# A change to a kernel

A Trainium2 kernel in raw Bass. Each change is traced through the code before it is run; then its result is given, and at the end why.

## The inputs

From the reference program:

~~~python
D_MODEL = 1024
BATCH = 1
SEQ = 128
DEPTH = 2
DEC_BATCH = 1
DEC_SEQ = 512
PAST_LEN = 128
GRID_W = 64
HEAD_DIM = 64
FNET_GROUPS = 8
FNET_GROUP_DIM = 64
FNET_WIDTH = FNET_GROUPS * FNET_GROUP_DIM
CONV_WIDTH = 512
CONV_K = 31
ATTN_HEADS = 8
ATTN_KV_HEADS = 2
ATTN_GROUP = ATTN_HEADS // ATTN_KV_HEADS
ATTN_Q = ATTN_HEADS * HEAD_DIM
ATTN_KV = ATTN_KV_HEADS * HEAD_DIM
WIN_HEADS = 8
WIN_KV_HEADS = 2
WIN_GROUP = WIN_HEADS // WIN_KV_HEADS
WIN_Q = WIN_HEADS * HEAD_DIM
WIN_KV = WIN_KV_HEADS * HEAD_DIM
WINDOW = 128
Q_BLOCK = 128
ROPE_THETA = 10000.0
N_BRANCH = 4
IN_SIZES = (FNET_WIDTH, 2 * CONV_WIDTH, ATTN_Q, ATTN_KV, ATTN_KV, WIN_Q, WIN_KV, WIN_KV, N_BRANCH * D_MODEL)
IN_COLS = sum(IN_SIZES)
N_KEYS = 128
N_EXPERTS = N_KEYS * N_KEYS
PEER_HEADS = 8
PEER_QDIM = 256
PEER_HALF = PEER_QDIM // 2
PEER_TOPK = 16
PEER_CHUNK = 128
EPS = 1e-6
NEG_INF = -1e30
kernel_name = "hybrid_diffusion_prefix_peer_step"
~~~

The reference program's inputs, by name, type and shape:

~~~text
x_prompt: float32 [1, 128, 1024]
x_sample: float32 [1, 512, 1024]
cache_attn_k: float32 [1, 2, 128, 2, 64]
cache_attn_v: float32 [1, 2, 128, 2, 64]
cache_win_k: float32 [1, 2, 128, 2, 64]
cache_win_v: float32 [1, 2, 128, 2, 64]
c: float32 [1, 1024]
c_ctx: float32 [1024]
norm1_g: float32 [2, 1024]
norm2_g: float32 [2, 1024]
w_ada: float32 [2, 1024, 6144]
b_ada: float32 [2, 6144]
w_in: float32 [2, 1024, 7168]
b_gate: float32 [2, 4, 1024]
w_fourier_out: float32 [2, 512, 1024]
conv_dw: float32 [2, 31, 512]
conv_b: float32 [2, 512]
conv_ln_g: float32 [2, 512]
conv_ln_b: float32 [2, 512]
w_conv_out: float32 [2, 512, 1024]
q_norm_g: float32 [2, 64]
k_norm_g: float32 [2, 64]
w_attn_out: float32 [2, 512, 1024]
win_sink: float32 [2, 8]
w_win_out: float32 [2, 512, 1024]
w_out: float32 [2, 1024, 1024]
w_peer_q: float32 [2, 1024, 2048]
peer_subkeys: float32 [2, 2, 128, 128]
peer_u: float32 [2, 16384, 1024]
peer_v: float32 [2, 16384, 1024]
final_norm_g: float32 [1024]
~~~

## The kernel

This version passes the check below. Parts that the changes do not touch are left out, as marked.

~~~python
from contextlib import ExitStack
import numpy as np
import concourse.bass as bass
from concourse import mybir
F32 = mybir.dt.float32
I32 = mybir.dt.int32
U32 = mybir.dt.uint32
ALU = mybir.AluOpType
ACT = mybir.ActivationFunctionType
AX = mybir.AxisListType
P = 128
D = 1024
DEPTH = 2
KD = D // P
# ... lines 15 to 34 left out
N_MOD, N_CP, N_QP, N_MG, N_OP, N_PQ = 24, 4, 8, 32, 4, 8
AHEAD = 8
AT_CP = 0
AT_QP = AT_CP + N_CP
AT_MD = AT_QP + N_QP
AT_MG = AT_MD + N_MOD
AT_OP = AT_MG + N_MG
AT_PQ = AT_OP + N_OP
BLOCKS = AT_PQ + N_PQ
# ... lines 44 to 62 stand in the diff
SLOT_W = 2048
MG_W = 12 * P
CHUNKS = ((0, 1), (2, 3, 4))
WIDTH = tuple(len(c) * P for c in CHUNKS)
CHUNK = [c for c, tiles in enumerate(CHUNKS) for t in tiles]
PLACE = [tiles.index(t) * P for tiles in CHUNKS for t in tiles]
SPLIT = WIDTH[0]
# ... lines 70 to 73 left out
MG_GROUPS = [(AT_MERGE + 3 * (s // 2) + s % 2, AT_MERGE + 3 * ((s + 1) // 2) + (s + 1) % 2) for s in range(N_MG)]
# ... lines 75 to 86 left out
def groups():
    plan = [(2, 2)] * AT_MERGE + [(2, 1), (2, 1), (2, 0)] * (N_MG // 2) + [(2, 1)] * (AT_END - AT_OUT)
# ... lines 89 to 98 left out
PE_AT = {n: i for i, n in enumerate(PE_SLOTS)}
DVE_AT = {n: i for i, n in enumerate(DVE_SLOTS)}
# ... lines 101 to 104 left out
OPENED = {(t, p): sum(map(len, OPENS[:t])) + i + 1 for t in range(TILES) for i, p in enumerate(OPENS[t])}
# ... lines 106 to 119 left out
    homes, before, opened, free, last, fresh = [], [], [], list(FIRST), {}, dict(FIRST)
# ... lines 121 to 130 left out
        last[s] = n
# ... lines 132 to 138 left out
ROWS_0 = 4
# ... lines 140 to 147 left out
        self.sem, self.per, self.first = sem, per, first
    def at(self, layer, n):
        return layer * self.per + (n + self.first)
# ... lines 151 to 165 left out
def program(nc, ws, cst, tabs, masks, ppd, cvec, rowd, fing, skd, kcd, vcd, tables, xin,
            y_out, nk_out):
    with ExitStack() as ctx:
        def sb(name, shape, dt=F32):
            return ctx.enter_context(nc.sbuf_tensor(name, shape, dt))
# ... lines 171 to 173 left out
        H = sb("H", [P, KD * TOK])
        hTc = [H[:, 0:KD * SPLIT].rearrange("p (k n) -> p k n", k=KD), H[:, KD * SPLIT:].rearrange("p (k n) -> p k n", k=KD)]
        A = sb("A", [P, 2560 + 1792 + 6400])
        Fin = A[:, 0:2560].rearrange("p (t n) -> p t n", t=TILES)
        V = A[:, 2560:4352].rearrange("p (b n) -> p b n", b=7)
        TM = A[:, 4352:10752].rearrange("p (t n) -> p t n", t=TILES)
        M = sb("M", [P, TILES * D])
        convh = M[:, 0:CJ * CPAD].rearrange("p (j n) -> p j n", j=CJ)
        SQ = M[:, 0:CJ * SPAN].rearrange("p (j n) -> p j n", j=CJ)
        G = M[:, 2880:4160].rearrange("p (c n) -> p c n", c=2)
# ... lines 184 to 196 stand in the diff
                return W[:, n % WS * MG_W:(n % WS + 1) * MG_W]
            return W[:, n % WS * SLOT_W:(n % WS + 1) * SLOT_W] if n % WS < 3 else B2[:, 0:SLOT_W]
        XS = [B[:, 0:1024], B[:, 1024:2048]]
        JX = B[:, 3584:4608]
        XSc = [[A[:, 4352:5376], A[:, 5376:6400]], [B2[:, 2048:3072], B2[:, 3072:4096]]]
        JXc = [XA[:, 2048:3072], B2[:, 4096:5120]]
        AR = B[:, 2048:2048 + 2 * 256]
        AM = M[:, 3328:3584]
        R = sb("R", [P, 5376])
        ring = [B1[:, 0:2048], H[:, 0:2048], W[:, 6144:8192], W[:, 0:2048], W[:, 2048:4096], W[:, 4096:6144], B1[:, 2048:4096],
                A[:, 0:2048], A[:, 2048:4096], B2[:, 0:2048], H[:, 2048:4096], B2[:, 2048:4096], B2[:, 4096:6144],
                R[:, 1024:3072], A[:, 6912:8960]]
        CS = R[:, 0:4096].rearrange("p (c t n) -> p c t n", c=2, t=4)
        C1, S1 = R[:, 4096:4224], R[:, 4224:4352]
        Pb = [R[:, 768:1408], XA[:, 0:512]]
        PT = [A[:, 0:2560].rearrange("p (i c n) -> p i c n", i=5, c=4), XA[:, 512:2560].rearrange("p (i c n) -> p i c n", i=4, c=4)]
        qT = R[:, 1408:2432].rearrange("p (y n) -> p y n", y=2)
        kTa = R[:, 2432:3200]
        kTw = R[:, 3200:4096]
        nrm = [R[:, 4400 + i * 50:4450 + i * 50] for i in range(3)]
        g1c = [[A[:, 0:1024], A[:, 1024:2048]], [None, R[:, 2048:3072]]]
        g2c = [R[:, 1024:2048], R[:, 3072:4096]]
        rows_at = [g1c[0][0], g1c[0][0], g1c[0][1], g1c[0][1], g2c[0], g2c[0], g1c[1][1], g1c[1][1], g2c[1], g2c[1]]
# ... lines 220 to 228 stand in the diff
        acc = A[:, 4352:5376]
        wgt = A[:, 6640:6896]
        gdiag = [T[:, 0:512], M[:, 2560:3072]]
# ... lines 232 to 235 left out
        io = sb("io", [P, 2 * TOPK + DEPTH])
        pp = sb("pp", [P, DEPTH, PPW])
        cT = sb("cT", [P, KD, 32])
        row = sb("row", [P, DEPTH, 2 * HD + HEADS])
        nsink = sb("nsink", [P, HEADS])
        skT = sb("skT", [P, 2, P])
        bgh = sb("bgh", [P, DEPTH, 32])
        adaT = sb("adaT", [P, 48, 2])
        aff = sb("aff", [P, 2, 4, KD])
        s1 = sb("s1", [P, 4 * TILES])
# ... lines 246 to 251 stand in the diff
        w_used = sig("w_used")
        c_pad = sig("c_pad")
        silu_c = sig("silu_c")
# ... lines 255 to 283 left out
        ln_o = sig("ln_o", 1)
# ... lines 285 to 306 left out
        mg_g = sig("mg_g", 2 * N_MG)
        mg_sg = sig("mg_sg", 2 * N_MG)
        mg_ev = sig("mg_ev", 2 * N_MG, 2)
# ... lines 310 to 335 left out
        block = ctx.enter_context(nc.Block())
        @block.sync
        def _(sp):
            for dst, src in ((x[:, :, :], xin.rearrange("(t p) n -> p t n", p=P)),
                             (cs[:, :, :], cst[:, 0:512].rearrange("p (c n) -> p c n", c=4)),
                             (rope[:, :, :, :], cst[:, 512:1024].rearrange("p (c t n) -> p c t n", c=2, t=4)),
                             (io[:, :], cst[:, 1024:1024 + 2 * TOPK + DEPTH]),
                             (pp[:, :, :], ppd.rearrange("p (l n) -> p l n", l=DEPTH)),
                             (cT[:, :, 0:2], cvec.rearrange("p (k s) -> p k s", k=KD)),
                             (row[:, :, :], rowd.partition_broadcast(P))):
                sp.dma_start(dst, src).then_inc(cst_in.sem, 16)
            for n in range(AHEAD):
                if n >= WS:
                    sp.wait_ge(w_used.sem, n + 1)
                sp.dma_start(home(n), ws[n * P:(n + 1) * P, :]).then_inc(w_in[n % WS].sem, 16)
            for l in range(0, DEPTH):
                sp.wait_ge(layer_done.sem, layer_done.at(l, 0))
                if l:
                    sp.dma_start(y_out[2 * P:, :].rearrange("(t p) n -> p t n", p=P), x[:, 2:5, :]).then_inc(x_out.sem, 16)
                def load(n):
                    if n == BLOCKS:
                        sp.wait_ge(pe_used.sem, pe_used.at(l, PE_AT[LAST_LENT] + 1))
                    sp.wait_ge(w_used.sem, used(l, BLOCKS) if n in range(BLOCKS, BLOCKS + WS) else
# ... lines 359 to 371 stand in the diff
                sp.dma_start(M[:, 2048:2560], masks[:, :]).then_inc(kv_in.sem, 16)
                sp.dma_start(kTa[:, 4 * P:5 * P], kcd[2 * l * P:(2 * l + 1) * P, :]).then_inc(kv_in.sem, 16)
                sp.dma_start(kTw[:, 6 * P:7 * P], kcd[(2 * l + 1) * P:(2 * l + 2) * P, :]).then_inc(kv_in.sem, 16)
                sp.dma_start(V[:, 6, :], vcd[bass.ds(l * P, P), :]).then_inc(kv_in.sem, 16)
# ... lines 376 to 382 stand in the diff
                for n in range(BLOCKS + 6, LOADS):
                    load(n)
            sp.wait_ge(layer_done.sem, DEPTH + 1)
            sp.dma_start(R[:, 0:D], fing.partition_broadcast(P)).then_inc(f_g.sem, 16)
            sp.wait_ge(f_y.sem, TILES)
            sp.dma_start(y_out.rearrange("(t p) n -> p t n", p=P), h2).then_inc(out_done.sem, 16)
            sp.wait_ge(out_done.sem, 16)
            sp.wait_ge(nk_done.sem, 64 * DEPTH)
        @block.gpsimd
        def _(pool):
            for l in range(0, DEPTH):
# ... lines 394 to 398 left out
                for n in range(TILES * SLOTS):
# ... lines 400 to 404 left out
                    elif b in DVE_AT:
                        pool.wait_ge(dve_used.sem, dve_used.at(l, DVE_AT[b] + 1))
                    elif OPENED_BY[n] == "queries0":
                        pool.wait_ge(pq_s.sem, pq_s.at(l, UNITS))
                    elif OPENED_BY[n] == "queries1":
                        pool.wait_ge(pq_s.sem, pq_s.at(l, 2 * UNITS))
                    elif OPENED_BY[n] == "attention":
                        pool.wait_ge(a_on.sem, a_on.at(l, 4 * TILES))
                    elif OPENED_BY[n] == "norm1":
                        pool.wait_ge(n_ht.sem, n_ht.at(l, 2 * TILES))
                    elif OPENED_BY[n] in KEYS_OF:
                        pool.wait_ge(ei_ok.sem, ei_ok.at(l, (KEYS_OF[OPENED_BY[n]] + 1) * PH))
                    pool.indirect_dma_start(
                        out=ring[s], out_offset=None, in_=tables[:, :],
                        in_offset=bass.IndirectOffsetOnAxis(ap=EI[:, n:n + 1], axis=0),
                    ).then_inc(got[s].sem, 16)
# ... lines 421 to 427 stand in the diff
                    pe.wait_ge(n_ht.sem, n_ht.at(l, free + 1))
                for k in range(KD):
                    last = pe.transpose(ps[:, bk + k // 4, (k % 4) * P:(k % 4 + 1) * P], xs[:, k * P:(k + 1) * P], ident)
                last.then_inc(n_tp.sem, 1)
            def experts(l, q):
                g = GROUPS[q]
                bk = 6 - (g.tile % 2) * 2
# ... lines 435 to 438 left out
                for n in g.pe:
                    v_row = ring[HOME[n]][:, D:ROW]
                    pe.wait_ge(diag_ok.sem, diag_ok.at(l, PE_AT[n] + 1))
                    for c in range(2):
                        mm = pe.matmul(ps[:, bk + c, :], diag[PE_AT[n] % DIAGS], v_row[:, c * 512:(c + 1) * 512],
# ... lines 444 to 459 stand in the diff
                n = AT_OP + c * AGAIN + part
                bk, w, t = i % 2 * 2, home(n), CHUNKS[c][i]
# ... lines 462 to 465 left out
                for k in range(KD):
                    last = pe.matmul(ps[:, bk + part // 2, (part % 2) * 256:(part % 2 + 1) * 256], mTc[c][:, k, i * P:(i + 1) * P],
# ... lines 468 to 470 left out
                elif part == 3:
                    last.then_inc(op_ps.sem, 1)
            def row_transposes(l, c, i):
                bk, t = i % 2 * 2, CHUNKS[c][i]
# ... lines 475 to 479 left out
                for k in range(KD):
                    last = pe.transpose(ps[:, bk + k // 4, (k % 4) * P:(k % 4 + 1) * P], hTc[c][:, k, i * P:(i + 1) * P], ident)
                last.then_inc(h2_ps.sem, 1)
            def queries(l, c, hp):
                n = AT_PQ + c * AGAIN + hp // 2
                w = home(n)
                if hp % 2 == 0:
                    arrived(l, n)
                for k in range(KD):
                    o = k * 256 + hp % 2 * P
                    last = pe.matmul(ps[:, hp % 2, 0:WIDTH[c]], w[:, o:o + P], hTc[c][:, k, :], start=(k == 0), stop=(k == KD - 1))
                last.then_inc(w_used.sem if hp % 2 else pq_ps.sem, 1)
            def key_scores(l, c, hp):
                pe.wait_ge(pq_q.sem, pq_q.at(l, c * UNITS + hp + 1))
                pe.wait_ge(pq_s.sem, pq_s.at(l, c * UNITS + hp - 1))
                for i in range(len(CHUNKS[c])):
                    last = pe.matmul(ps[:, 2 + hp % 2, i * P:(i + 1) * P], QSc[c][hp % 2][:, i * P:(i + 1) * P], skT[:, hp % 2, :],
                                     start=True, stop=True)
                last.then_inc(pq_sp.sem, 1)
            pe.sem_inc(w_used.sem, WS)
# ... lines 500 to 502 left out
            for l in range(0, DEPTH):
                pe.wait_ge(layer_done.sem, layer_done.at(l, 0))
                def modulation(q):
                    for s0 in (0, 2):
                        for s in (s0, s0 + 1):
                            pe.wait_ge(w_in[s].sem, (q + 1) * 16)
                        for k in range(KD):
                            for s in (s0, s0 + 1):
                                last = pe.matmul(psm[32 * s:32 * s + 32, q * 256:q * 256 + 256], cT[:, k, :],
                                                 home(q * WS + s)[:, k * 256:(k + 1) * 256], start=(k == 0), stop=(k == KD - 1))
# ... lines 513 to 519 left out
                def vector_products(j):
                    for s in range(WS):
                        arrived(l, AT_MD + j * WS + s)
                    pe.wait_ge(md_ok.sem, md_ok.at(l, j))
# ... lines 524 to 530 stand in the diff
                    pe.wait_ge(md_ar.sem, md_ar.at(l, j + 1))
                    for m in range(2):
                        last = pe.transpose(ps[:, 7, 256 + m * P:256 + (m + 1) * P], AM[:, m * P:(m + 1) * P], ident)
# ... lines 534 to 548 left out
                for j in range(CJ):
                    arrived(l, AT_CP + j)
                    pe.wait_ge(cp_ev.sem, cp_ev.at(l, j + 1 - 2))
                    bk = (j % 2) * 4
                    for c in range(2):
                        for bank in range(2):
                            for k in range(KD):
                                last = pe.matmul(ps[:, bk + 2 * c + bank, 0:WIDTH[bank]],
                                                 home(AT_CP + j)[:, k * 256 + c * P:k * 256 + c * P + P], hTc[bank][:, k, :],
# ... lines 558 to 560 left out
                for q in range(0, N_QP // WS):
                    for s in range(WS):
                        arrived(l, AT_QP + q * WS + s)
                        for t in range(TILES):
                            g = s * TILES + t
                            pe.wait_ge(qp_ev.sem, qp_ev.at(l, q * WS * TILES + g + 1 - 4))
                            for k in range(KD):
                                last = pe.matmul(ps[:, g % 4, 0:256], hTc[CHUNK[t]][:, k, PLACE[t]:PLACE[t] + P],
                                                 home(AT_QP + q * WS + s)[:, k * 256:(k + 1) * 256], start=(k == 0), stop=(k == KD - 1))
# ... lines 570 to 610 left out
                def values(n, t, g, y):
# ... lines 612 to 615 left out
                    for i in range(nb):
                        block = 0 if t is None else (1, 2, 3, 4, 6)[i] if not y else t + i if i < 3 else 6
# ... lines 618 to 622 left out
                def attention(n, t):
# ... lines 624 to 635 left out
                    if (n, -1) in MOD_AT[l]:
                        vector_products(MOD_AT[l][(n, -1)])
# ... lines 638 to 641 left out
                    def scores(p):
# ... lines 643 to 649 left out
                        elif not y:
# ... lines 651 to 667 left out
                    for p in range(UNITS + 1):
# ... lines 669 to 678 left out
                        if p in (8, 16):
                            values(n, t, p // 8 - 1, 0)
                        if p == 9:
# ... lines 682 to 687 stand in the diff
                            vector_transposes(MOD_TP[l][(n, p)])
                attention(0, None)
                pe.wait_ge(kv_in.sem, kv_in.at(l, 64))
                pe.wait_ge(pads.sem, pads.at(l, 2))
                attention(1, 0)
                values(1, 0, 1, 1)
                def gate_rows(i):
                    pe.wait_ge(rw_dg.sem, rw_dg.at(l, i + 1))
# ... lines 696 to 707 stand in the diff
                        out_part(l, 0, i, part)
                for i, t in enumerate(CHUNKS[0]):
# ... lines 710 to 720 left out
                pe.wait_ge(rw_ev.sem, rw_ev.at(l, ROWS_0))
                pe.wait_ge(md_ok.sem, md_ok.at(l, len(MODS[l])))
# ... lines 723 to 726 left out
                for s in range(N_MG):
                    mix_gates(l, 1, s)
                    if s + ROWS_0 < len(GATE_ROWS):
                        gate_rows(s + ROWS_0)
                    mix_branch(l, 1, s)
# ... lines 732 to 738 left out
                for i, t in enumerate(CHUNKS[1]):
# ... lines 740 to 745 left out
                for hp in range(UNITS):
# ... lines 747 to 749 left out
                    if hp in KEY_GROUPS:
                        experts(l, AT_KEYS + KEY_GROUPS.index(hp) - 1)
# ... lines 752 to 754 left out
        @block.scalar
        def _(act):
# ... lines 757 to 759 left out
            def modulate(l, t, at, kind, bk):
                act.wait_ge(n_tp.sem, n_tp.at(l, at + 1))
                for k in range(KD):
                    last = act.activation(hTc[CHUNK[t]][:, k, PLACE[t]:PLACE[t] + P], ps[:, bk + k // 4, (k % 4) * P:(k % 4 + 1) * P],
                                          ACT.Identity, bias=aff[:, min(t, 1), 2 * kind + 1, k:k + 1],
# ... lines 765 to 774 stand in the diff
                act.wait_ge(h2_ps.sem, h2_ps.at(l, t + 1))
                if c:
                    act.wait_ge(ei_ok.sem, ei_ok.at(l, 2 * PH))
                act.copy(h2[:, t, :].rearrange("p (b n) -> p b n", b=2), ps[:, i % 2 * 2:i % 2 * 2 + 2, :]).then_inc(h2_ev.sem, 1)
            def score_copy(l, c, hp):
# ... lines 780 to 783 left out
                for i, t in enumerate(CHUNKS[c]):
                    last = act.copy(KS[t][:, o:o + P], ps[:, 2 + hp % 2, i * P:(i + 1) * P])
                last.then_inc(pq_s.sem, 1)
            def query_copy(l, c, hp):
                if hp % 2:
                    act.wait_ge(w_used.sem, used(l, AT_PQ + c * AGAIN + hp // 2 + 1))
# ... lines 790 to 793 left out
                act.copy(QSc[c][hp % 2][:, 0:WIDTH[c]], ps[:, hp % 2, 0:WIDTH[c]]).then_inc(pq_q.sem, 1)
# ... lines 795 to 818 left out
            for l in range(0, DEPTH):
# ... lines 820 to 826 left out
                for j in range(CJ):
                    act.wait_ge(w_used.sem, used(l, AT_CP + j + 1))
                    act.wait_ge(cp_ev.sem, cp_ev.at(l, j - 1))
                    bk = (j % 2) * 4 + 2
                    act.activation(G[:, j % 2, 0:SPLIT], ps[:, bk, 0:SPLIT], ACT.Sigmoid)
                    act.activation(G[:, j % 2, SPLIT:TOK], ps[:, bk + 1, 0:TOK - SPLIT], ACT.Sigmoid).then_inc(cp_sg.sem, 1)
                act.wait_ge(pads.sem, pads.at(l, 1))
                for c in range(N_QP):
                    for t in range(TILES):
# ... lines 836 to 838 left out
                        else:
                            act.wait_ge(w_used.sem, used(l, AT_QP + c + 1))
# ... lines 841 to 856 left out
                for j in range(CJ):
# ... lines 858 to 872 left out
                    act.copy(BRc[1][:, 0, j, :], ps[:, 1, 0:TOK - SPLIT]).then_inc(fo_o.sem, 1)
                act.wait_ge(ln_n.sem, ln_n.at(l, 1))
                for j in range(CJ):
                    gap = 2 * PAD
                    act.activation(BRc[0][:, 1, j, 0:P], YC[:, j, 0:P], ACT.Silu, bias=par("lb", j), scale=par("lg", j))
                    act.activation(BRc[0][:, 1, j, P:SPLIT], YC[:, j, P + gap:SPLIT + gap], ACT.Silu,
                                   bias=par("lb", j), scale=par("lg", j))
                    last = act.activation(BRc[1][:, 1, j, :], YC[:, j, SPLIT + gap:SPAN], ACT.Silu,
                                          bias=par("lb", j), scale=par("lg", j))
                last.then_inc(ln_o.sem, 1)
# ... lines 883 to 888 left out
                def outputs(n, g, y):
                    o = PLACE[n]
                    act.wait_ge(a_o.sem, a_o.at(l, 4 * n + 2 * g + y + 1))
                    act.copy(BRc[CHUNK[n]][:, 2 + y, 2 * g:2 * g + 2, o:o + P],
                             ps[:, 5, 0:2 * P].rearrange("p (j n) -> p j n", n=P)).then_inc(a_on.sem, 1)
                def attention(n, t):
# ... lines 895 to 904 left out
                    def exps(p):
# ... lines 906 to 910 left out
                        if nb == 5:
                            src = ps[:, 0:2, 0:HALF]
                            dst = Pb[0].rearrange("p (i n) -> p i n", i=2)
                        else:
                            src, dst = ps[:, 2 * y, 0:nb * P], Pb[y][:, 0:nb * P]
                        if y:
                            u = 2 * i + s
                            act.activation(sm[:, 3, 1:2], nsink[:, u:u + 1], ACT.Exp, bias=sm[:, 1, 1:2], scale=-1.0)
                        act.activation(dst, src, ACT.Exp, bias=sm[:, 1, y:y + 1], scale=SCALE,
# ... lines 920 to 929 left out
                    for p in range(UNITS + 1):
# ... lines 931 to 940 left out
                        if (n, p) in MOD_OUT[l]:
                            j = MOD_OUT[l][(n, p)]
                            act.wait_ge(w_used.sem, used(l, AT_MD + (j + 1) * WS))
# ... lines 944 to 949 stand in the diff
                attention(1, 0)
                outputs(1, 1, 0)
                outputs(1, 1, 1)
                def gate_rows(i):
                    act.wait_ge(rw_ps.sem, rw_ps.at(l, i + 1))
# ... lines 955 to 964 stand in the diff
                for i in range(len(CHUNKS[0])):
                    row_copy(l, 0, i)
                for hp in range(UNITS):
# ... lines 968 to 975 left out
                for s in range(N_MG):
                    sigmoid(l, 1, s)
                    if s + ROWS_0 < len(GATE_ROWS):
                        gate_rows(s + ROWS_0)
# ... lines 980 to 984 left out
                for i, t in enumerate(CHUNKS[1]):
# ... lines 986 to 990 left out
                for hp in range(UNITS):
# ... lines 992 to 994 left out
                    if hp in KEY_GROUPS:
                        experts(l, AT_KEYS + KEY_GROUPS.index(hp))
# ... lines 997 to 1001 left out
        @block.vector
        def _(v):
            def square_sum(t, to):
                return v.scalar_tensor_tensor(out=to, in0=x[:, t, :], scalar=1.0, in1=x[:, t, :], op0=ALU.mult, op1=ALU.mult,
                                              accum_out=s1[:, 2 * TILES + t:2 * TILES + t + 1])
            def means(ssq):
                v.drain()
                v.tensor_scalar(out=s1[:, 0:TILES], in0=s1[:, 2 * TILES:3 * TILES], scalar1=1.0 / D, scalar2=EPS,
                                op0=ALU.mult, op1=ALU.add).then_inc(ssq.sem, 1)
# ... lines 1011 to 1014 left out
            def normed(l, t, xs, free):
                if free is not None:
                    v.wait_ge(n_tp.sem, n_tp.at(l, free + 1))
                v.tensor_scalar(out=xs, in0=x[:, t, :], scalar1=s1[:, 3 * TILES + t:3 * TILES + t + 1], scalar2=None,
                                op0=ALU.mult).then_inc(n_xs.sem, 1)
# ... lines 1020 to 1022 left out
            v.sem_inc(mg_ev.sem, 2)
# ... lines 1024 to 1029 left out
            for l in range(0, DEPTH):
# ... lines 1031 to 1045 left out
                def modulation():
                    v.wait_ge(w_used.sem, WS + AHEAD)
# ... lines 1048 to 1087 left out
                for j in range(CJ):
                    v.wait_ge(cp_sg.sem, cp_sg.at(l, j + 1))
                    bk = (j % 2) * 4
# ... lines 1091 to 1094 left out
                    v.tensor_tensor(out=convh[:, j, gap + SPLIT:gap + TOK], in0=ps[:, bk + 1, 0:TOK - SPLIT],
                                    in1=G[:, j % 2, SPLIT:TOK], op=ALU.mult).then_inc(cp_ev.sem, 1)
# ... lines 1097 to 1156 left out
                v.tensor_scalar(out=RSTD.rearrange("p (b n) -> p b n", b=2), in0=ps[:, 2:4, 0:h], scalar1=EPS, scalar2=None,
                                op0=ALU.add).then_inc(ln_v.sem, 1)
# ... lines 1159 to 1161 left out
                for j in range(CJ):
                    last = v.tensor_tensor(out=YC[:, j, :], in0=YC[:, j, :], in1=RSTD, op=ALU.mult)
                last.then_inc(ln_n.sem, 1)
                def attention(n, t):
# ... lines 1166 to 1172 left out
                    def maxima(p):
# ... lines 1174 to 1181 left out
                        if not y:
                            last = v.tensor_scalar(out=sm[:, 1, 0:1], in0=sm[:, 0, 0:1], scalar1=-SCALE, scalar2=None, op0=ALU.mult)
                        else:
                            last = v.tensor_scalar(out=sm[:, 1, 1:2], in0=sm[:, 0, 1:2], scalar1=-SCALE,
                                                   scalar2=nsink[:, u:u + 1], op0=ALU.mult, op1=ALU.min)
                        last.then_inc(a_m.sem, 1)
                    def inverse(p):
# ... lines 1189 to 1191 left out
                        if y:
                            v.tensor_tensor(out=sm[:, 5, 1:2], in0=total, in1=sm[:, 3, 1:2], op=ALU.add)
# ... lines 1194 to 1198 left out
                        v.tensor_scalar(out=probs, in0=probs, scalar1=sm[:, 4, y:y + 1], scalar2=None, op0=ALU.mult)\
                            .then_inc(a_p.sem, 1)
                    for p in range(UNITS + 1):
# ... lines 1202 to 1205 left out
                                inverse(p)
                                weighed(q0 + 1 + p)
                        else:
                            if p:
# ... lines 1210 to 1215 stand in the diff
                    gate, side, half = GATE_ROWS[i]
                    if i:
                        v.wait_ge(rw_ps.sem, rw_ps.at(l, i))
                    j0 = (2 + 3 * gate) * KD + half * 4
                    v.tensor_tensor(out=gdiag[i >= ROWS_0].rearrange("p (j n) -> p j n", j=4),
                                    in0=ident.unsqueeze(1).broadcast_to([P, 4, P]),
# ... lines 1222 to 1239 stand in the diff
                    if t == CHUNKS[c][-1]:
                        v.wait_ge(w_used.sem, used(l, AT_PQ + c * AGAIN))
                    else:
                        v.wait_ge(op_ps.sem, op_ps.at(l, t + 1 - c))
                    v.tensor_tensor(out=to.rearrange("p (b n) -> p b n", b=2), in0=ps[:, bk:bk + 2, :],
                                    in1=g1c[c][min(t, 1)].rearrange("p (b n) -> p b n", b=2), op=ALU.mult).then_inc(op_x.sem, 1)
                    v.drain()
                    v.tensor_tensor(out=x[:, t, :], in0=x[:, t, :], in1=to, op=ALU.add)
                    v.drain()
                    square_sum(t, to)
# ... lines 1250 to 1272 left out
                def pair_tops(w, t, h):
                    v.tensor_copy(w.sf, w.si)
                    v.tensor_tensor(out=w.cand.rearrange("p (a b) -> p a b", a=TOPK),
                                    in0=w.sv[:, 0, :].unsqueeze(2).broadcast_to([P, TOPK, TOPK]),
                                    in1=w.sv[:, 1, :].unsqueeze(1).broadcast_to([P, TOPK, TOPK]), op=ALU.add)
# ... lines 1278 to 1292 left out
                def numbers(w, t, h):
                    v.tensor_tensor(out=w.EQ, in0=w.EQ, in1=w.sf.unsqueeze(2).broadcast_to(full), op=ALU.mult)
# ... lines 1295 to 1315 left out
                def gates(g):
# ... lines 1317 to 1320 left out
                    v.tensor_reduce(out=total, in_=e3, axis=AX.X, op=ALU.add)
# ... lines 1322 to 1324 left out
                    v.tensor_tensor(out=e3, in0=e3, in1=inverse.unsqueeze(2).broadcast_to([P, heads, TOPK]), op=ALU.mult)
                    v.drain()
                def weights(q):
# ... lines 1328 to 1330 left out
                    v.tensor_tensor(out=wgt[:, c:c + w], in0=gel[:, c:c + w], in1=GT[:, n:n + w], op=ALU.mult)
                    v.drain().then_inc(wgt_ok.sem, 1)
                def sums(q):
                    g = GROUPS[q]
                    for n in g.dve:
                        v_row, o = ring[HOME[n]][:, D:ROW], n % (2 * SLOTS)
                        if n in DVE_FIRST:
                            last = v.tensor_scalar(out=acc, in0=v_row, scalar1=wgt[:, o:o + 1], scalar2=None, op0=ALU.mult)
                        else:
                            v.wait_ge(dve_used.sem, dve_used.at(l, DVE_AT[n]))
                            last = v.scalar_tensor_tensor(out=acc, in0=v_row, scalar=wgt[:, o:o + 1], in1=acc, op0=ALU.mult,
                                                          op1=ALU.add)
                        last.then_inc(dve_used.sem, 1)
                def residual(t):
# ... lines 1345 to 1348 left out
                    v.tensor_tensor(out=a2, in0=a2, in1=ps[:, 6 - (t % 2) * 2:8 - (t % 2) * 2, :], op=ALU.add)
                    v.drain()
                    v.tensor_tensor(out=acc, in0=acc, in1=g2c[min(t, 1)], op=ALU.mult)
                    v.drain()
                    xt = x[:, t, :]
                    v.tensor_tensor(out=xt, in0=xt, in1=acc, op=ALU.add)
# ... lines 1355 to 1368 left out
                def experts(q):
                    products(q)
                    weighed(q)
# ... lines 1372 to 1381 stand in the diff
                v.wait_ge(nk_done.sem, nk_done.at(l, 64))
                means(n_ssq)
                inverse_roots(n_sq, n_sq.at(l, 2))
                for i, t in enumerate(CHUNKS[0]):
# ... lines 1386 to 1395 left out
                gate_diagonals(ROWS_0)
                for s in range(N_MG):
                    if s:
                        mix(1, s - 1)
                    for q in range(*MG_GROUPS[s]):
                        experts(q)
                    if s + ROWS_0 + 1 < len(GATE_ROWS):
                        gate_diagonals(s + ROWS_0 + 1)
                mix(1, N_MG - 1)
# ... lines 1405 to 1419 left out
                for hp in range(UNITS):
                    if hp in KEY_GROUPS:
                        experts(AT_KEYS + KEY_GROUPS.index(hp))
# ... lines 1423 to 1441 left out
            for t in range(TILES):
                v.scalar_tensor_tensor(out=h2[:, t, :], in0=x[:, t, :], scalar=s1[:, 3 * TILES + t:3 * TILES + t + 1],
                                       in1=R[:, 0:D], op0=ALU.mult, op1=ALU.mult).then_inc(f_y.sem, 1)
# ... lines 1445 to 1473 left out
def kernel(**inp):
# ... lines 1475 to 1477 left out
    def cols(w, width=256):
        d, k, n = w.shape
        return w.reshape(d, k // P, P, n // width, width).transpose(0, 3, 2, 1, 4).reshape(d, n // width, P, -1)
    w_in = g["w_in"]
    f, c_a, c_g, aq, ak, av, wq, wk, wv, gl = np.split(
        w_in, np.cumsum([512, 512, 512, 512, 128, 128, 512, 128, 128]), axis=2)
# ... lines 1484 to 1493 left out
    ws = np.concatenate([cols(g["w_ada"]), cols(conv), cols(aq), cols(wq), cols(np.concatenate([ak, wk, av, wv], 2)), cols(f),
# ... lines 1495 to 1519 left out
~~~

## The check

Each version is built for the chip and then run in the instruction-level simulator with its race detector on. The run must end, and the outputs must be finite and agree with the reference within bounds. A version can fail by a data race, a semaphore race, a deadlock, NaN or inf, wrong values, a read of memory that it has not written, or a refusal by the build. The simulator fills memory that was never written with NaN and refuses most reads of bytes that still belong to an earlier tile.

## Change 1, to the kernel above

~~~diff
--- before.py
+++ after.py
@@ -44,19 +44,39 @@
 AGAIN = BLOCKS - AT_MG
 LOADS = BLOCKS + AGAIN
 WS = 4
+BESIDE = 13
+STEPS_TO = (0, 2, 5, 7, 9, 11)
+def order(l):
+    vectors = len(MODS[l])
+    loads = list(range(AT_MD))
+    for j in range(vectors):
+        loads += range(AT_MG + (STEPS_TO[j - 1] if j else 0), AT_MG + STEPS_TO[j])
+        loads += range(AT_MD + j * WS, AT_MD + (j + 1) * WS)
+    return loads + list(range(AT_MG + STEPS_TO[vectors - 1], LOADS))
 def nth(l, n):
-    return AHEAD + l * LOADS + n - (AHEAD if l == DEPTH - 1 and n >= AT_MG else 0)
+    return AHEAD + l * LOADS + PLACES[l][n]
+def slot(l, n):
+    return nth(l, n) % WS
 def used(l, n):
-    return WS + nth(l, n)
+    return WS + nth(l, n - 1) + 1
 def ws_block(l, n):
     if n < AT_MD:
         return l * BLOCKS + N_MOD + n
     if n < AT_MG:
         m = n - AT_MD
         return l * BLOCKS + AHEAD + m if m < N_MOD - AHEAD else (l + 1) * BLOCKS + m - (N_MOD - AHEAD)
+    if n < AT_MG + N_MG:
+        j, b = merge_part(0, n - AT_MG)
+        return l * BLOCKS + AT_MG + 4 * j + b
     return l * BLOCKS + n - (AGAIN if n >= BLOCKS else 0)
+def merge_part(c, s):
+    if c:
+        return s // 4, s % 4
+    return (s % KD, s // KD) if s < 2 * KD else ((s - 2 * KD) // 2, 2 + s % 2)
 MODS = [[(l, q) for q in range(2, 6)] + [(l + 1, q) for q in range(2) if l + 1 < DEPTH] for l in range(DEPTH)]
-MOD_AT = [{(None, -1): 0, (0, 4): 1, (0, 10): 2, (1, -1): 3, (1, 4): 4, (1, 9): 5}, {(None, -1): 0, (0, 5): 1, (1, -1): 2, (1, 6): 3}]
+PLACES = [{n: i for i, n in enumerate(order(l))} for l in range(DEPTH)]
+MOD_AT = [{(None, -1): 0, (0, 4): 1, (0, 11): 2, (1, 0): 3, (1, 5): 4, (1, 10): 5}, {(None, -1): 0, (0, 4): 1, (0, 11): 2, (1, 0): 3}]
+STEP_AT = {(n, p): s for s, (n, p) in enumerate([(0, p) for p in (0, 2, 5, 7, 9, 12, 14)] + [(1, p) for p in (1, 3, 6, 8, 11, 13)])}
 MOD_OUT = [{(n or 0, p + 1): j for (n, p), j in at.items()} for at in MOD_AT]
 MOD_TP = [{(n or 0, p + 2): j for (n, p), j in at.items()} for at in MOD_AT]
 MOD_ADD = [{(n or 0, p + 3): j for (n, p), j in at.items()} for at in MOD_AT]
@@ -184,13 +204,15 @@
         RSTD = M[:, 4192:4192 + SPAN]
         XA = x[:, 2:5, :].rearrange("p t n -> p (t n)")
         MK = M[:, 2048:2560].rearrange("p (a n) -> p a n", a=4)
-        mTc = [XA[:, 0:2048].rearrange("p (k n) -> p k n", k=KD), A[:, 6912:9984].rearrange("p (k n) -> p k n", k=KD)]
+        mTc = [M[:, 0:2048].rearrange("p (k n) -> p k n", k=KD), A[:, 6912:9984].rearrange("p (k n) -> p k n", k=KD)]
         h2 = M[:, :].rearrange("p (t n) -> p t n", t=TILES)
         B = sb("B", [P, 10240 + WS * SLOT_W])
         B1, B2, W = B[:, 0:16 * SPLIT], B[:, 16 * SPLIT:10240], B[:, 10240:]
         BRc = [b.rearrange("p (b j n) -> p b j n", b=4, j=CJ) for b in (B1, B2)]
         YC = B2[:, 3072:3072 + CJ * SPAN].rearrange("p (j n) -> p j n", j=CJ)
-        def home(n):
+        def home(n, l=0):
+            if AT_MD <= n < AT_OP:
+                return W[:, slot(l, n) * SLOT_W:(slot(l, n) + 1) * SLOT_W]
             if n < BLOCKS:
                 return W[:, n % WS * SLOT_W:(n % WS + 1) * SLOT_W]
             if n < AT_OP + AGAIN:
@@ -220,9 +242,9 @@
         EI = R[:, 4096:4096 + TILES * SLOTS].bitcast(I32)
         GT = R[:, 4736:4736 + TILES * SLOTS]
         T = sb("T", [P, 640])
-        SGc = [[XA[:, 2048:2304], XA[:, 2304:2560]], [A[:, 9984:10368], A[:, 10368:10752]]]
-        PRc = [R[:, 1024:1280], M[:, 2048:2432]]
-        QSc = SGc
+        SGc = [[M[:, 3584:3840], M[:, 3840:4096]], [A[:, 9984:10368], A[:, 10368:10752]]]
+        PRc = [M[:, 4096:4352], M[:, 2048:2432]]
+        QSc = [[XA[:, 2048:2304], XA[:, 2304:2560]], SGc[1]]
         KS = [B1[:, 2048:4096], M[:, 3072:5120], B2[:, 2048:4096], B2[:, 4096:6144], R[:, 1024:3072]]
         small = Small(A[:, 5376:5376 + SMALL])
         diag = [R[:, i * P:(i + 1) * P] for i in range(DIAGS)]
@@ -246,6 +268,10 @@
         s2 = sb("s2", [P, 2 * PH])
         sm = sb("sm", [P, 8, 2])
         ps = ctx.enter_context(nc.psum_tensor("ps", [P, 8, 512], F32))
+        def gates_at(c, s):
+            return ps[:, 6, 0:SPLIT] if not c and s < BESIDE else ps[:, s % 2 * 2, 0:WIDTH[c]]
+        def branch_at(c, s):
+            return ps[:, 6, SPLIT:2 * SPLIT] if not c and s < BESIDE else ps[:, s % 2 * 2 + 1, 0:WIDTH[c]]
         cst_in = sig("cst_in")
         layer_done = sig("layer_done", 1, 1)
         w_in = [sig(f"w_in{s}") for s in range(WS)]
@@ -359,13 +385,14 @@
                                used(l, AT_OP + AGAIN) if n in range(AT_OP + AGAIN, AT_OP + AGAIN + WS) else nth(l, n) + 1)
                     block = ws_block(l, n)
                     width = MG_W if AT_MG <= n < AT_OP or BLOCKS <= n < AT_OP + AGAIN else SLOT_W
-                    sp.dma_start(home(n)[:, 0:width], ws[block * P:(block + 1) * P, 0:width]).then_inc(w_in[n % WS].sem, 16)
+                    sp.dma_start(home(n, l)[:, 0:width], ws[block * P:(block + 1) * P, 0:width]).then_inc(w_in[slot(l, n)].sem, 16)
                 for n in range(AT_CP, AT_QP):
                     load(n)
                 sp.dma_start(R[:, 0:4352], tabs[:, :]).then_inc(tab_in.sem, 16)
                 sp.dma_start(skT[:, :, :], skd[bass.ds(l * P, P), :].rearrange("p (c n) -> p c n", c=2))\
                     .then_inc(sk_in.sem, 16)
-                for n in range(AT_QP, AT_MD + WS):
+                loads = order(l)
+                for n in loads[AT_QP:AT_MD + WS]:
                     load(n)
                 sp.wait_ge(fo_ops.sem, fo_ops.at(l, CJ))
                 sp.wait_ge(ln_o.sem, ln_o.at(l, 1))
@@ -376,7 +403,7 @@
                 sp.wait_ge(kq_ok.sem, kq_ok.at(l, 1))
                 for i, src in enumerate((TM[:, 0, 512:640], V[:, 0, 0:128], TM[:, 0, 1152:1280], V[:, 0, 128:256])):
                     sp.dma_start(nk_out[bass.ds((l + i * DEPTH) * P, P), :], src).then_inc(nk_done.sem, 16)
-                for n in (*range(AT_MD + WS, AT_MD + WS * len(MODS[l])), *range(AT_MG, BLOCKS + 6)):
+                for n in loads[AT_MD + WS:loads.index(BLOCKS + 6)]:
                     load(n)
                 sp.wait_ge(a_on.sem, a_on.at(l, 4 * TILES))
                 sp.dma_start(x[:, 2:5, :], (y_out if l else xin)[2 * P:, :].rearrange("(t p) n -> p t n", p=P)).then_inc(x_in.sem, 16)
@@ -421,7 +448,7 @@
         @block.tensor
         def _(pe):
             def arrived(l, n):
-                pe.wait_ge(w_in[n % WS].sem, (nth(l, n) // WS + 1) * 16)
+                pe.wait_ge(w_in[slot(l, n)].sem, (nth(l, n) // WS + 1) * 16)
             def norm_transposes(l, t, at, xs, bk, free):
                 pe.wait_ge(n_xs.sem, n_xs.at(l, at + 1))
                 if free is not None:
@@ -444,16 +471,21 @@
                                        start=(n in PE_FIRST), stop=(PE_AT[n] + 1 == PE_BY[g.tile]))
                     mm.then_inc(pe_used.sem, 1)
             def mix_gates(l, c, s):
-                w, bk, h = home(AT_MG + c * AGAIN + s), s % 2 * 2, hTc[c]
+                w, h = home(AT_MG + c * AGAIN + s, l), hTc[c]
                 arrived(l, AT_MG + c * AGAIN + s)
-                pe.wait_ge(mg_ev.sem, mg_ev.at(l, c * N_MG + s - 1))
+                if c or s >= BESIDE + 2:
+                    pe.wait_ge(mg_ev.sem, mg_ev.at(l, c * N_MG + s - 1))
+                elif s:
+                    pe.wait_ge(mg_sg.sem, mg_sg.at(l, s))
                 for k in range(KD):
-                    last = pe.matmul(ps[:, bk, 0:WIDTH[c]], w[:, k * P:(k + 1) * P], h[:, k, :], start=(k == 0), stop=(k == KD - 1))
+                    last = pe.matmul(gates_at(c, s), w[:, k * P:(k + 1) * P], h[:, k, :], start=(k == 0), stop=(k == KD - 1))
                 last.then_inc(mg_g.sem, 1)
             def mix_branch(l, c, s):
-                w, bk, br = home(AT_MG + c * AGAIN + s), s % 2 * 2 + 1, BRc[c]
+                w, br = home(AT_MG + c * AGAIN + s, l), BRc[c][:, merge_part(c, s)[1]]
+                if not c and s < BESIDE:
+                    pe.wait_ge(mg_ev.sem, mg_ev.at(l, s))
                 for k in range(CJ):
-                    last = pe.matmul(ps[:, bk, 0:WIDTH[c]], w[:, (KD + k) * P:(KD + k + 1) * P], br[:, s % 4, k, :],
+                    last = pe.matmul(branch_at(c, s), w[:, (KD + k) * P:(KD + k + 1) * P], br[:, k, :],
                                      start=(k == 0), stop=(k == CJ - 1))
                 last.then_inc(w_used.sem, 1)
             def out_part(l, c, i, part):
@@ -524,7 +556,7 @@
                     for k in range(KD):
                         for s in range(WS):
                             last = pe.matmul(ps[32 * s:32 * s + 32, 7, 0:256], cT[:, k, :],
-                                             home(AT_MD + j * WS + s)[:, k * 256:(k + 1) * 256], start=(k == 0), stop=(k == KD - 1))
+                                             home(AT_MD + j * WS + s, l)[:, k * 256:(k + 1) * 256], start=(k == 0), stop=(k == KD - 1))
                             if k == KD - 1:
                                 last.then_inc(w_used.sem, 1)
                 def vector_transposes(j):
@@ -682,6 +714,12 @@
                             values(n, t, 0, 1)
                         if beside and p < UNITS:
                             experts(l, q0 + p)
+                        if (n, p) in STEP_AT:
+                            if STEP_AT[n, p] == KD:
+                                pe.wait_ge(ln_o.sem, ln_o.at(l, 1))
+                            mix_gates(l, 0, STEP_AT[n, p])
+                        if (n, p - 1) in STEP_AT:
+                            mix_branch(l, 0, STEP_AT[n, p - 1])
                         if p >= 0 and (n, p) in MOD_AT[l]:
                             vector_products(MOD_AT[l][(n, p)])
                         if (n, p) in MOD_TP[l]:
@@ -696,12 +734,11 @@
                     pe.wait_ge(rw_ev.sem, rw_ev.at(l, i - 1))
                     pe.matmul(ps[:, 4 + i % 2, :], onesD, gdiag[i >= ROWS_0], start=True, stop=True).then_inc(rw_ps.sem, 1)
                 pe.wait_ge(a_on.sem, a_on.at(l, 8))
-                pe.wait_ge(ln_o.sem, ln_o.at(l, 1))
-                for s in range(N_MG):
+                for s in range(BESIDE, N_MG):
                     mix_gates(l, 0, s)
                     mix_branch(l, 0, s)
-                    if s % 4 == 1 and s // 4 < ROWS_0:
-                        gate_rows(s // 4)
+                    if s >= 16 and s % 4 == 1:
+                        gate_rows(s // 4 - 4)
                 pe.wait_ge(mg_m.sem, mg_m.at(l, KD))
                 for i in range(len(CHUNKS[0])):
                     for part in range(4):
@@ -765,10 +802,10 @@
                                           scale=aff[:, min(t, 1), 2 * kind, k:k + 1])
                 last.then_inc(n_ht.sem, 1)
             def sigmoid(l, c, s):
-                j, b, w = s // 4, s % 4, WIDTH[c]
+                (j, b), w = merge_part(c, s), WIDTH[c]
                 act.wait_ge(mg_g.sem, mg_g.at(l, c * N_MG + s + 1))
                 act.wait_ge(mg_ev.sem, mg_ev.at(l, c * N_MG + s - 1))
-                act.activation(SGc[c][s % 2][:, 0:w], ps[:, s % 2 * 2, 0:w], ACT.Tanh, bias=bgh[:, l, b * KD + j:b * KD + j + 1],
+                act.activation(SGc[c][s % 2][:, 0:w], gates_at(c, s), ACT.Tanh, bias=bgh[:, l, b * KD + j:b * KD + j + 1],
                                scale=0.5).then_inc(mg_sg.sem, 1)
             def row_copy(l, c, i):
                 t = CHUNKS[c][i]
@@ -944,6 +981,8 @@
                             act.copy(AM, ps[:, 7, 0:256]).then_inc(md_ar.sem, 1)
                         if beside and p < UNITS:
                             experts(l, q0 + 1 + p)
+                        if (n, p) in STEP_AT:
+                            sigmoid(l, 0, STEP_AT[n, p])
                 if l:
                     act.wait_ge(x_out.sem, 16 * l)
                 attention(0, None)
@@ -955,10 +994,10 @@
                     v, side, half = GATE_ROWS[i]
                     act.activation(rows_at[i][:, half * 512:(half + 1) * 512], ps[:, 4 + i % 2, :],
                                    ACT.Copy, scale=float(CONV) * (1.0 if v else 0.5)).then_inc(rw_ev.sem, 1)
-                for s in range(N_MG):
+                for s in range(BESIDE, N_MG):
                     sigmoid(l, 0, s)
-                    if s % 4 == 1 and s // 4 < ROWS_0:
-                        gate_rows(s // 4)
+                    if s >= 16 and s % 4 == 1:
+                        gate_rows(s // 4 - 4)
                 roots(l, 1)
                 for i, t in enumerate(CHUNKS[0]):
                     modulate(l, t, TILES + t, 1, i % 2 * 2)
@@ -1210,6 +1249,8 @@
                                 inverse(p - 1)
                             if p < UNITS:
                                 maxima(p)
+                        if (n, p - 2) in STEP_AT:
+                            mix(0, STEP_AT[n, p - 2])
                         if (n, p) in MOD_ADD[l]:
                             vector(MOD_ADD[l][(n, p)])
                 def gate_diagonals(i):
@@ -1222,18 +1263,18 @@
                                     in1=adaT[:, j0:j0 + 4, side].unsqueeze(2).broadcast_to([P, 4, P]),
                                     op=ALU.mult).then_inc(rw_dg.sem, 1)
                 def mix(c, s):
-                    n, w, bk = c * N_MG + s, WIDTH[c], s % 2 * 2 + 1
-                    dst = mTc[c][:, s // 4, :]
-                    to = dst if s % 4 == 0 else PRc[c][:, 0:w]
+                    n, w, (j, b) = c * N_MG + s, WIDTH[c], merge_part(c, s)
+                    dst = mTc[c][:, j, :]
+                    to = dst if b == 0 else PRc[c][:, 0:w]
                     v.wait_ge(mg_sg.sem, mg_sg.at(l, n + 1))
                     v.wait_ge(w_used.sem, used(l, AT_MG + c * AGAIN + s + 1))
-                    v.scalar_tensor_tensor(out=to, in0=SGc[c][s % 2][:, 0:w], scalar=1.0, in1=ps[:, bk, 0:w], op0=ALU.add, op1=ALU.mult)\
+                    v.scalar_tensor_tensor(out=to, in0=SGc[c][s % 2][:, 0:w], scalar=1.0, in1=branch_at(c, s), op0=ALU.add, op1=ALU.mult)\
                         .then_inc(mg_ev.sem, 1)
                     last = v.drain()
-                    if s % 4:
+                    if b:
                         v.tensor_tensor(out=dst, in0=dst, in1=to, op=ALU.add)
                         last = v.drain()
-                    if s % 4 == 3:
+                    if b == 3:
                         last.then_inc(mg_m.sem, 1)
                 def mixed(c, i):
                     bk, t, to = i % 2 * 2, CHUNKS[c][i], JXc[c]
@@ -1372,10 +1413,10 @@
                 attention(0, None)
                 attention(1, 0)
                 gate_diagonals(0)
-                for s in range(N_MG):
+                for s in range(BESIDE, N_MG):
                     mix(0, s)
-                    if s % 4 == 2 and s // 4 + 1 < ROWS_0:
-                        gate_diagonals(s // 4 + 1)
+                    if s >= 16 and s % 4 == 2 and s // 4 - 3 < ROWS_0:
+                        gate_diagonals(s // 4 - 3)
                 v.wait_ge(rw_ev.sem, rw_ev.at(l, ROWS_0))
                 for i in range(len(CHUNKS[0])):
                     mixed(0, i)
~~~

### Trace

1. The hunks, in order.
- Constants: `BESIDE`, `STEPS_TO`, `order`, `slot`, `PLACES`, `merge_part`, `STEP_AT` and a new `MOD_AT`. `nth`, `used` and `ws_block` are rewritten.
- Buffers: `mTc[0]` goes from XA to M[0:2048], `SGc[0]` to M[3584:4096], `PRc[0]` to M[4096:4352]. `QSc[0]` keeps XA. `home` takes a layer.
- PSUM: `gates_at` and `branch_at` put gates and branch of steps 0 to 12 in bank 6, columns 0:256 and 256:512.
- SP: `load` uses `slot`, and the loads follow `order(l)`.
- PE: new waits in `mix_gates` and `mix_branch`; 13 steps move into attention; `gate_rows` moves to s = 17, 21, 25, 29.
- ACT: `sigmoid` uses `gates_at` and runs in attention.
- DVE: `mix` runs two iterations after its step; `gate_diagonals` moves.

2. Load order. The constants are AT_MD=12, AT_MG=36, AT_OP=68, AT_PQ=72, BLOCKS=80, AGAIN=44, LOADS=124. Layer 0 order is 0..11, MD0-3, MG0-1, MD4-7, MG2-4, MD8-11, MG5-6, MD12-15, MG7-8, MD16-19, MG9-10, MD20-23, MG11 onward. PE consumes a merge block at p+1: steps 0 and 1 at p=1 and 3, products 1 at p=4; steps 2 to 4 at 6, 8, 10, products 2 at 11; steps 5 and 6 at 13 and 15, products 3 at (1,0); steps 7 and 8 at (1,2) and (1,4), products 4 at (1,5); steps 9 and 10 at (1,7) and (1,9), products 5 at (1,10). The orders agree. Layer 1 stops after products 3, then runs MG7 onward, which also agrees.

3. Do `slot` and `n % WS` agree outside the reordered range? In layer 0 `PLACES[n]` is n there, and nth = 8+n. In layer 1 eight blocks are missing, so nth = 8+124+n-8 for n >= AT_OP. Each is n modulo 4, so `w_in[slot]` and `home` name the same slot. SP waits for `nth+1` with WS=4 already added, so the block four places earlier has been consumed. Closed.

4. `used(l, n)` looks up n-1. `used(l, AT_MD + (j+1)*WS)` finds the last block of group j, which exists for every j used. `used(1, AT_MG)` would be a missing key, but no printed line asks for it. `loads[4:16]` is 4..15, and `loads[16:index(86)]` followed by `range(86, LOADS)` covers the rest.

5. Arithmetic of the merge. Steps 0..7 give b=0 with j=0..7, so `dst` is written first. Steps 8..15 add b=1, and steps 16..31 give (0,2),(0,3),(1,2) and so on. `mg_m` counts eight, as PE waits for KD. Host blocks `4*j+b` match, and so does the bias index `b*KD+j`. Branch 1 is first read at step 8, where PE waits for `ln_o`. Branches 2 and 3 come at s>=16, after `a_on` 8. Branch 0 is read at p=1; the printed `fo_o` increment follows its ACT copy of `BRc[1]`, and the PE wait that would cover `BRc[0]` is left out.

6. New homes in M. convh and SQ lie in M[0:2048], both used before `ln_n`. `G` covers 2880:4160 and is read by DVE before `cp_ev`. RSTD starts at 4192 and is last read by DVE itself before attention. AM ends at 3584, where `SGc[0]` starts; MK is 2048:2560. Does `h2[:, 0]`, which is M[0:1024], overwrite mTc[0] early? `row_copy` waits `h2_ps`, raised by PE after all `out_part(l, 0, ...)`. The Trainium skill says that matmuls complete in program order. Closed.

7. Deadlock in attention? Step 1: PE gates at p=2 wait `mg_sg` 1, from ACT at p=0. Its branch at p=3 waits `mg_ev.at(l,1)`, from DVE `mix(0)` at p=2, which needs branch 0 at PE p=1. Step 6 is at (0,14), and its mix at p=16 is still inside `range(UNITS + 1)` if UNITS is 16, as `p in (8, 16)` suggests. Step 12 mixes at (1,15). Sigmoid(s) waits for mixes through s-2. No cycle is printed.

8. Handover at s=13: gates use bank 2, s=14 bank 0, s=15 bank 2 with a wait for `mix(13)`. `a_on` 8 stands before them. Row gates: PE 17, 21, 25, 29 give i=0..3; DVE diagonals 1..3 at 18, 22, 26. Matching.

9. Accumulation bits in bank 6. Gates finish all eight k before the branch starts, and the branch finishes all four before the next gates. `start=True` clears bits and not data, so the other half keeps its values. No wrong sum arises.

10. Who else touches bank 6 at the same time? Take s=1. PE at p=2 runs `pe.wait_ge(mg_sg.sem, mg_sg.at(l, s))`, which means sigmoid(0) is done, and then writes ps[:,6,0:256]. DVE at p=2 runs `mix(0, 0)`, reading ps[:,6,256:512]. Its waits are `mg_sg` 1 and `w_used` for branch 0, met by ACT's sigmoid(0) and by PE p=1. Does anything put mix(0) before gates(1)? The only signal of mix(0) is `mg_ev`, and PE reads it in `mix_branch(1)`, after gates(1). DVE does mix(0) after `maxima(2)`, so a PE wait on attention work before it does not cover mix(0). The columns are disjoint, but bank and all four quadrants are the same.

11. Second pair: ACT sigmoid(0) reads 6[0:256] at the end of its p=0. PE branch(0) at p=1 waits only `mg_ev.at(l, 0)`, which is l*64+2, already met by earlier increments. It writes 6[256:512]. ACT runs exps(0) before sigmoid(0), so the attention chain through exps(0) does not order the sigmoid. Third pair: sigmoid(1) waits for `mg_ev.at(l,0)` only, so ACT may read bank 6 beside mix(0). Before the change gates and branch had separate banks, s%2*2 and +1, and both were freed by `mg_ev`.

12. The Trainium skill, on PSUM, says that two different engines in one bank and quadrant at once collide even at disjoint columns, with no arbitration, and that a semaphore must guard by bank. The waits here guard by bytes. The previous code gives the 256-wide results `ps[:, g % 4, 0:256]` whole banks, and `vector_products` waits `md_ok` before rewriting bank 7, which fits bank-wise discipline.

13. Weighing. Order, slots, counters and M homes close on the printed lines. The standing fault is the shared bank 6, met first in attention(0) at p=1 and p=2 and repeated through step 12. If the detector judged bytes only, the waits would suffice and the version would pass. With bank conflicts counted, the forecast is a data race on PSUM bank 6.

Verdict before the run: it fails with a data race (chance of passing: 42 in 100).

### Result

The version failed with a data race.

~~~text
PsumBankConflict: PSUM bank conflict (core 0): Activation READ(ps) and the earlier PE WRITE(ps) both use PSUM bank 6, partitions 0-31, and nothing orders them: the earlier instruction is PE instruction #699 and engine Activation is only synchronized with PE instructions through #693.
Prior Instruction I-6616 :  PE Matmult out=[dt.float32@ps_set+3328:[[4096, 128], [1, 256]]] in=[dt.float32@B_set+768:[[18432, 128], [1, 256]], dt.float32@B_set+11648:[[18432, 128], [1, 128]]] start_tensor_calc=False stop_tensor_calc=True tile_size=(128, 128) tile_position=(0, 0)  update:S[w_used]++1
Current Instruction I-15743 : ACT Activation wait:S[mg_ev]>=1 out=[dt.float32@M_set+3584:[[5120, 128], [1, 256]]] in=[dt.float32@ps_set+3072:[[4096, 128], [1, 256]], dt.float32@bgh_set:[[64, 128], [1, 1]], 0.5, 0] func=ActivationFunctionType.Tanh  update:S[mg_sg]++1
~~~

## Trying a fix

Step 11 found this pair. `mg_ev` >= 1 marks ACT `sigmoid(0)`, reading bank 6 at ps+3072; PE #699, writing ps+3328 and raising `w_used`, ends `mix_branch(0)`. ACT is synchronised only through #693. The same unguarded bank leaves `mix(s)` beside later gates and sigmoid, as steps 10 and 11 say.

~~~diff
--- before.py
+++ after.py
@@ -474,8 +474,5 @@
                 w, h = home(AT_MG + c * AGAIN + s, l), hTc[c]
                 arrived(l, AT_MG + c * AGAIN + s)
-                if c or s >= BESIDE + 2:
-                    pe.wait_ge(mg_ev.sem, mg_ev.at(l, c * N_MG + s - 1))
-                elif s:
-                    pe.wait_ge(mg_sg.sem, mg_sg.at(l, s))
+                pe.wait_ge(mg_ev.sem, mg_ev.at(l, s if not c and s < BESIDE else c * N_MG + s - 1))
                 for k in range(KD):
                     last = pe.matmul(gates_at(c, s), w[:, k * P:(k + 1) * P], h[:, k, :], start=(k == 0), stop=(k == KD - 1))
@@ -484,5 +481,5 @@
                 w, br = home(AT_MG + c * AGAIN + s, l), BRc[c][:, merge_part(c, s)[1]]
                 if not c and s < BESIDE:
-                    pe.wait_ge(mg_ev.sem, mg_ev.at(l, s))
+                    pe.wait_ge(mg_sg.sem, mg_sg.at(l, s + 1))
                 for k in range(CJ):
                     last = pe.matmul(branch_at(c, s), w[:, (KD + k) * P:(KD + k + 1) * P], br[:, k, :],
~~~

Bank 6 now runs gates(s), sigmoid(s), branch(s), mix(s), gates(s+1), each ordered by a semaphore. Sigmoid(s+1) inherits the order through `mg_g`. The risk is a deadlock: gates(1) at PE p=2 needs mix(0) after `maxima(2)`, whose scores likely precede it in PE. Every later mix falls no later than the next step's iteration. Left-out users of bank 6, or a hidden fault in the new M homes, are the remaining doubts. Chance of passing: 78 in 100.

The patched version passed the check.

The run confirms that the two waits end the reported conflict with no deadlock; it was not run on a chip. The patch cures the fault. It gives up the overlap of branch(s) with sigmoid(s) and of gates(s+1) with mix(s), but keeps the merge steps inside attention. That scores(2) precede gates(1) rests on left-out lines, as the forecast's "likely" admits. Neither hunk was tested alone.

## Why change 1 failed

The deciding rule is in the Trainium skill's PSUM page and in the message: two engines need ordering per bank and quadrant, disjoint columns included. Before the change the branch had its own bank, `s % 2 * 2 + 1`, and `mg_ev` freed both banks before they were written again.

On a chip the overlap raises `PSUM_COLLISION` and the read mostly returns wrong data, by the same page; not run.

The trace in hindsight. The trace's forecast was right. Step 11 decided it with its second pair, and step 12 gives the rule.

Step 6 is false in "convh and SQ lie in M[0:2048]": `convh` holds four rows of at least TOK = 640 columns, so at least 2560. Step 11 is false in "waits for `mg_ev.at(l,0)` only": sigmoid(1) also waits `mg_g`, for gates(1), which does not order it with mix(0), so the third pair stands.

Step 5 left the wait for `BRc[0]` to unprinted lines, and step 7 assumed UNITS is 16. The result settles that disjoint columns of one bank count as a conflict. The pair of step 10, gates(1) against mix(0), is not in the message; the patched version orders it by `mg_ev`.

To carry over. When a change packs two results into one PSUM bank, check that every pair of accesses by different engines to the same bank and quadrant is ordered, including the next matmul against the reader of the neighbouring columns.
